# A change to a kernel

A Trainium2 kernel in raw Bass. Each change is traced through the code before it is run; then its result is given, and at the end why.

## The inputs

From the reference program:

~~~python
D_MODEL = 2048
BATCH = 1
SEQ = 256
DEPTH = 1
CHUNK = 64
HEAD_DIM = 64
N_HEADS_SWA = 16
N_KV_SWA = 4
N_HEADS_FOX = 16
WINDOW = 128
WINDOW_CHUNKS = WINDOW // CHUNK
Q_BLOCK = 128
ROPE_THETA = 10000.0
D_FF = 5632
CONV_W = 3
EPS = 1e-5
NEG_INF = -1e30
MIX_WIDTH = (N_HEADS_SWA + N_HEADS_FOX) * HEAD_DIM
SWA_Q = N_HEADS_SWA * HEAD_DIM
SWA_KV = N_KV_SWA * HEAD_DIM
FOX_W = N_HEADS_FOX * HEAD_DIM
IN_SPLITS = (SWA_Q, SWA_KV, SWA_KV, FOX_W, FOX_W, FOX_W, N_HEADS_FOX)
IN_WIDTH = SWA_Q + 2 * SWA_KV + 3 * FOX_W + N_HEADS_FOX
kernel_name = "hymba_swa_sink_fox_convffn"
_drawn_inputs = setup_inputs
def setup_inputs(seed: int = 0) -> dict:
    key = jax.random.key(seed)
    ks = jax.random.split(key, 14)
    f32 = jnp.float32
    x = jax.random.normal(ks[0], (BATCH, SEQ, D_MODEL), f32)
    norm_mix = 1.0 + 0.02 * jax.random.normal(ks[1], (DEPTH, D_MODEL), f32)
    w_in = jax.random.normal(ks[2], (DEPTH, D_MODEL, IN_WIDTH), f32) * D_MODEL ** -0.5
    sinks = 0.5 * jax.random.normal(ks[3], (DEPTH, N_HEADS_SWA), f32)
    b_f = jax.random.uniform(ks[4], (DEPTH, N_HEADS_FOX), f32, 1.0, 5.0)
    w_o = jax.random.normal(ks[5], (DEPTH, MIX_WIDTH, D_MODEL), f32) * MIX_WIDTH ** -0.5
    norm_ffn = 1.0 + 0.02 * jax.random.normal(ks[6], (DEPTH, D_MODEL), f32)
    w_up = jax.random.normal(ks[7], (DEPTH, D_MODEL, 2 * D_FF), f32) * D_MODEL ** -0.5
    conv_w = jax.random.normal(ks[8], (DEPTH, CONV_W, 2 * D_FF), f32) * CONV_W ** -0.5
    conv_b = 0.01 * jax.random.normal(ks[9], (DEPTH, 2 * D_FF), f32)
    w_down = jax.random.normal(ks[10], (DEPTH, D_FF, D_MODEL), f32) * D_FF ** -0.5
    norm_final = 1.0 + 0.02 * jax.random.normal(ks[11], (D_MODEL,), f32)
    return {"x": x, "norm_mix": norm_mix, "w_in": w_in, "sinks": sinks, "b_f": b_f,
            "w_o": w_o, "norm_ffn": norm_ffn, "w_up": w_up, "conv_w": conv_w,
            "conv_b": conv_b, "w_down": w_down, "norm_final": norm_final}
def setup_inputs(seed=0):
    import zlib
    import numpy as np
    out = dict(_drawn_inputs(seed))
    spreads = {}
    factors = {'norm_mix': 5.78, 'sinks': 8.0, 'norm_ffn': 3.85, 'conv_b': 8.0, 'norm_final': 2.909}
    for name, (base, spread) in spreads.items():
        noise = np.random.default_rng([zlib.crc32(name.encode()), seed]).standard_normal(out[name].shape)
        drawn = base * np.exp(spread * noise) if base else spread * noise
        out[name] = __import__('jax').numpy.asarray(drawn.astype(out[name].dtype))
    for name, factor in factors.items():
        out[name] = (out[name] * factor).astype(out[name].dtype)
    return out
~~~

## The kernel

This version passes the check below. Parts that the changes do not touch are left out, as marked.

~~~python
import numpy as np
import concourse.bass as bass
from concourse import mybir
from contextlib import ExitStack
F32 = mybir.dt.float32
R32 = mybir.dt.float32r
ALU = mybir.AluOpType
ACT = mybir.ActivationFunctionType
AX = mybir.AxisListType
P = 128
D = 2048
S = 256
KB = D // P
MT = S // P
HD = 64
# ... lines 16 to 18 left out
FB = F // P
EPS = 1e-5
QSCALE = HD ** -0.5
COL_QA, COL_KA, COL_VA = 0, 1024, 1280
COL_QF, COL_KF, COL_VF, COL_F = 1536, 2560, 3584, 4608
RING = 4
WARM = 9
WARM_AGAIN = 6
LEAD = 3
TILE = 1024
VA_COLS = 256 + NH
SLOT = 4 * VA_COLS
QUADS = 4
UP_PAIRS = FB // 4
QUAD_STEPS = 8
UP_DVE_STEPS = 10
GROUPS = D // 512
DOWN_TILES = FB // 2
T_QUAD = 8
QUAD_TILES = 16
VALUE_TILES = tuple(range(12, 16))
T_WO = T_QUAD + QUADS * QUAD_TILES
PAIRS = KB // 2
T_UP = T_WO + GROUPS * PAIRS
UP_TILES = 8
T_DOWN = T_UP + UP_PAIRS * 2 * UP_TILES
OUT_CUTS = (0, 512, 1024, 1536, D)
LAST = RING
# ... lines 47 to 53 left out
def down_plan():
    plan = []
    for g in range(2):
        for i, (half, kt) in enumerate((half, kt) for half in range(2) for kt in PLAIN_KT):
            plan.append((g, "plain", half, kt))
            if i in SUMS_AFTER[g]:
                plan += [(g, "sums", part, SUM_KT[SUMS_AFTER[g].index(i)]) for part in range(4)]
# ... lines 61 to 64 left out
GROUP_END = [max(t for t, d in enumerate(DOWN) if d[0] == g) + 1 for g in range(2)]
SUMS_END = [max(t for t, d in enumerate(DOWN) if d[0] == g and d[1] == "sums") + 1 for g in range(2)]
def sums_index(t):
    return sum(1 for d in DOWN[:t] if d[1] == "sums" and d[2] == 0)
def raw_slot(t):
    return t % RING if t < 4 * RING else (t - 3 * RING) % (RING + EXTRA)
def raw_before(t):
    return [s for s in range(t) if raw_slot(s) == raw_slot(t)]
def slot_loads(t):
    slot = raw_slot(t)
    return (T_DOWN // RING * 16 + (32 if slot % 2 == 0 else 0) if slot < RING else 0) + 16 * (len(raw_before(t)) + 1)
# ... lines 76 to 78 left out
assert TSUMS % 2 == 0
def turn_tile(turn, k):
    first, last = T_WO - 10, T_DOWN - 2
    return first + (turn * TURN_DMAS + k) * (last - first) // (TSUM_TURNS * TURN_DMAS)
WO_ORDER = [(0, 0), (0, 1), (0, 2), (0, 4), (0, 5), (0, 6), (1, 0), (1, 1), (1, 2), (1, 4),
            (0, 3), (0, 7), (1, 5), (1, 6), (1, 3), (1, 7)] + [(n, p) for n in (2, 3) for p in range(PAIRS)]
WO_LAST = [max(s for s, (g, _) in enumerate(WO_ORDER) if g == n) for n in range(GROUPS)]
# ... lines 86 to 104 stand in the diff
DVE_NORM_A = 15
ACT_EXP = {15: 0, NEXT: 1}
DVE_NORM = {NEXT: 0, NEXT + 1: 1}
TURN_A = NEXT
OUT_A = TURN_A + LEAD + RING
TURN = {NEXT + 2: 0, NEXT + 3: 1}
PE_VALUES = NEXT + 5
EVACUATE = NEXT + 6
JOIN_VALUES = NEXT + 2
BIAS = 10
PARTED = (0, 2)
class Steps:
    def __init__(self, eng, sem):
        self.eng, self.sem, self.base, self.k, self.i, self.per = eng, sem, 0, 0, 0, 0
    def loop(self, i, first, per):
        self.base, self.k = self.base + self.k - first * per, 0
# ... lines 121 to 124 left out
    def done(self, ins):
        ins.then_inc(self.sem, 1)
        self.k += 1
    def wait(self):
        self.eng.wait_ge(self.sem, self.i * self.per + (self.base + self.k))
# ... lines 130 to 138 left out
def program(nc, x, norm_mix, w_in, sinks, b_f, w_o, norm_ffn, w_up, conv_w, conv_b, w_down, norm_final,
            ident_c, tri_c, mask_b_c, cos_c, sin_c, out):
    ctx = ExitStack()
    with ctx:
# ... lines 143 to 146 left out
        def sem(name):
            return ctx.enter_context(nc.semaphore(name))
        raw = sb("raw", [P, RING, SLOT])
        split = sb("split", [P, RING, 2, SLOT], R32)
        hi, lo = split[:, :, 0], split[:, :, 1]
        nat = sb("nat", [P, MT, D])
        act_at = sbuf.cursor
        act_split = sb("act_split", [P, KB, 2, S], R32)
        act_hi, act_lo = act_split[:, :, 0], act_split[:, :, 1]
# ... lines 156 to 177 left out
        prob_t = sb("prob_t", [P, 2560])
# ... lines 179 to 205 left out
        moved = sb("moved", [P, 4, MT, SIDE, BLOCK])
# ... lines 207 to 241 left out
        d_w = [sem(f"d_w{i}") for i in range(RING + EXTRA)]
        t_done = [sem(f"t_done{i}") for i in range(2)]
        tsum_s = sem("tsum_s")
        d_x = [sem(f"d_x{i}") for i in range(4)]
        d_id, d_nrm, d_cnv, d_cst, d_tab, d_gf, d_out = (sem(n) for n in (
            "d_id", "d_nrm", "d_cnv", "d_cst", "d_tab", "d_gf", "d_out"))
        hi_done, lo_done, mm_done = sem("hi_done"), sem("lo_done"), sem("mm_done")
        hi_part, lo_part = sem("hi_part"), sem("lo_part")
        act_step, dve_step, pool_step = sem("act_step"), sem("dve_step"), sem("pool_step")
        cst_t, cst_c = sem("cst_t"), sem("cst_c")
        x_t, xhi, xlo = sem("x_t"), sem("xhi"), sem("xlo")
        d_bias = sem("d_bias")
        vf_s, trig_s = sem("vf_s"), sem("trig_s")
        half_s, kq_s, evac_d, evac_a = sem("half_s"), sem("kq_s"), sem("evac_d"), sem("evac_a")
        ones_s = sem("ones_s")
        rms1_root, rms1_done, diag_done, rms1_ps, r1b_done = (sem(n) for n in (
            "rms1_root", "rms1_done", "diag_done", "rms1_ps", "r1b_done"))
        f_abs, f_ln, nlf_s, fcum_ps, fcum_s, nft_ps, nft_s, nft_out, bias_s = (sem(n) for n in (
            "f_abs", "f_ln", "nlf_s", "fcum_ps", "fcum_s", "nft_ps", "nft_s", "nft_out",
            "bias_s"))
        tri_s, kta_s, swap_s, krope_s, nsink_s, quad_s, fq_s = (sem(n) for n in (
            "tri_s", "kta_s", "swap_s", "krope_s", "nsink_s", "quad_s", "fq_s"))
        va_s, never_s, sa_s, sf_s, maxa_s, expa_s, read_s, negmax_s, exp_s, proba_s, prob_s = (sem(n) for n in (
            "va_s", "never_s", "sa_s", "sf_s", "maxa_s", "expa_s", "read_s", "negmax_s", "exp_s", "proba_s", "prob_s"))
# ... lines 266 to 271 stand in the diff
            "s_fp", "shi_s", "slo_s", "first_s", "comb_s"))
        z_s, zsq_s, z_tot, z_root, z_rms, fin_a, fin_d, part_s, last_s = (sem(n) for n in (
            "z_s", "zsq_s", "z_tot", "z_root", "z_rms", "fin_a", "fin_d", "part_s", "last_s"))
        t13_dram = nc.dram_tensor("t13_dram", (TSUMS, P, TILE), F32).ap()
        t42_dram = nc.dram_tensor("t42_dram", (TSUMS, P, TILE), F32).ap()
        nft_dram = nc.dram_tensor("nft_dram", (NH, S), F32).ap()
        r2_dram = nc.dram_tensor("r2_dram", (MT, SIDE, BLOCK), F32).ap()
        win = w_in[0].rearrange("(t c p) n -> t p c n", p=P, c=4)
        wo = w_o[0].rearrange("(t c p) n -> t p c n", p=P, c=2)
# ... lines 281 to 284 left out
        def wide(t, slot):
            return t[:, slot, 0:TILE].rearrange("p (c n) -> p c n", c=2)
        def down_raw(t):
            return raw[:, raw_slot(t)] if raw_slot(t) < RING else (raw_4, raw_5)[raw_slot(t) - RING]
        def act_both(k):
            return act_split[:, k].rearrange("p a n -> p (a n)")
        def side_by_side(slot):
            return split[:, slot].rearrange("p a n -> p (a n)")[:, 0:2 * TILE].rearrange("p (c a n) -> p c a n", c=4, a=2)
        def with_gates(t, slot):
            return t[:, slot].rearrange("p (c n) -> p c n", c=4)
        flat = prob[:]
        rows = flat[:, D:D + 5 * P].rearrange("p (j n) -> p j n", j=5)
        prob_a = flat[:, 0:1024].rearrange("p (i n) -> p i n", i=8)
# ... lines 298 to 304 stand in the diff
        ss1 = small[:, 2:4]
        root1 = small[:, 4:6]
        r1c = small[:, 6:8]
        ss3 = small[:, 8:16].rearrange("p (m g) -> p m g", m=2)
        part3 = small[:, 16:18]
        root3 = small[:, 18:20]
# ... lines 311 to 314 left out
        r2_block, r2_rows = conv_o[:, 1, 0, 0:BLOCK], conv_o[:, 0, 0, 0:BLOCK]
        r2c = r2_block[:, 0:MT]
        g1 = cst[:, 0:KB]
        g2 = cst[:, KB:2 * KB]
# ... lines 319 to 322 left out
        def _(sp):
            def load_x(c):
                for m in range(MT):
                    sp.dma_start(nat[:, m, c * 512:(c + 1) * 512],
                                 x[0, m * P:(m + 1) * P, c * 512:(c + 1) * 512]).then_inc(d_x[c], 16)
            def load(t, slot, dst, src):
                sp.wait_ge(lo_done, t - (RING - 1))
                sp.dma_start(dst, src).then_inc(d_w[slot], 16)
            def blocks_out(q):
                sp.wait_ge(ta_s, q + 1)
                for a in range(SIDE):
                    sp.dma_start(flat[:, a * 256:(a + 1) * 256],
                                 prob_t[a * BLOCK:(a + 1) * BLOCK, 0:1024].rearrange("p (b x) -> p b x", b=SIDE)).then_inc(d_pa, 16)
            def attention(s, q):
                if s == OUT_A:
                    blocks_out(q)
            def load_unit(j, n, col, attend):
                for kt in range(4):
                    load(j * QUAD_TILES + (T_QUAD + 4 * n + kt), kt, narrow(raw, kt), win[kt][:, :, bass.ds(col, 256)])
                    if attend:
                        attention(4 * n + kt + NEXT, j - 1)
            for kt in range(4):
                va_slot, ka_slot = 2 * kt % RING, (2 * kt + 1) % RING
                if kt == 0:
                    load_x(0)
                    sp.dma_start(rows[0:KB, 0], norm_mix.rearrange("a (b p) -> (a b) p", p=P)).then_inc(d_nrm, 16)
                if 2 * kt >= RING:
                    sp.wait_ge(lo_done, 2 * kt - (RING - 1))
                sp.dma_start(with_gates(raw, va_slot)[:, :, 0:256], win[kt][:, :, COL_VA:COL_VA + 256]).then_inc(d_w[va_slot], 16)
                sp.dma_start(with_gates(raw, va_slot)[:, :, 256:VA_COLS], win[kt][:, :, COL_F:COL_F + NH]).then_inc(d_w[va_slot], 16)
                if 2 * kt >= RING:
                    sp.wait_ge(lo_done, 2 * kt + 1 - (RING - 1))
                sp.dma_start(narrow(raw, ka_slot), win[kt][:, :, COL_KA:COL_KA + 256]).then_inc(d_w[ka_slot], 16)
                if kt < 3:
                    load_x(kt + 1)
            for dst, src in ((cos_t[:], cos_c), (sin_t[:], sin_c), (tri_f[:], tri_c), (mask_b[:], mask_b_c)):
                sp.dma_start(dst, src).then_inc(d_tab, 16)
            def quad(j, attend):
                for n, col in enumerate((COL_QA, COL_KF, COL_QF, COL_VF)):
                    load_unit(j, n, j * 256 + col, attend)
                    if n == 2:
                        sp.wait_ge(nft_out, 16)
                        sp.wait_ge(fcum_s, 1)
                        sp.wait_ge(trig_s, 2)
                        sp.dma_start(key_bias[:, bass.ds(j * 4, 4), P:384],
                                     nft_dram[bass.ds(j * 4, 4)].partition_broadcast(P)).then_inc(d_bias, 16)
# ... lines 369 to 382 stand in the diff
                elif raw_before(t):
                    sp.wait_ge(lo_done, T_DOWN + raw_before(t)[-1] + 1)
                else:
                    sp.wait_ge(glo_s, UP_PAIRS)
                dst = down_raw(t)[:, 0:TILE]
                if kind == "plain" or part == 0:
                    sp.dma_start(dst.rearrange("p (c n) -> p c n", c=2),
                                 wdn[kt][:, :, (2 * g + part) * 512:(2 * g + part + 1) * 512]).then_inc(d_w[raw_slot(t)], 16)
                elif part == 1:
                    sp.dma_start(dst[:, 512:TILE], wdn[kt][:, 1, (2 * g + 1) * 512:(2 * g + 2) * 512]).then_inc(d_w[raw_slot(t)], 16)
                else:
                    j = sums_index(t - part)
                    sp.wait_ge(tsum_s, j + 1)
                    sp.dma_start(dst, (t13_dram, t42_dram)[part - 2][j]).then_inc(d_w[raw_slot(t)], 16)
            for m in range(MT):
                for k in (1, 0, 2, 3):
                    if k == 0 and m == 1:
                        continue
                    if k == 0:
                        sp.wait_ge(fin_a, 1)
                    else:
                        sp.wait_ge(fin_d, 3 * m + k)
                    cols = slice(OUT_CUTS[k], OUT_CUTS[k + 1])
                    sp.dma_start(out[0, m * P:(m + 1) * P, cols], nat[:, m, cols]).then_inc(d_out, 16)
            sp.wait_ge(d_out, 128)
        @block.gpsimd
        def _(pool):
            pool.memset(ones[:], 1.0).then_inc(ones_s, 1)
            pool.wait_ge(d_x[1], 32)
            for j in range(3):
                pool.dma_start(rows[0:2 * FB, 1 + j], conv_w[0, j].rearrange("(b p) -> b p", p=P)).then_inc(d_cnv, 16)
            pool.dma_start(rows[0:2 * FB, 4], conv_b.rearrange("a (b p) -> (a b) p", p=P)).then_inc(d_cnv, 16)
# ... lines 415 to 480 left out
        def _(act):
            act.dma_start(ident[:], ident_c).then_inc(d_id, 16)
            act.dma_start(rows[KB:2 * KB, 0], norm_ffn.rearrange("a (b p) -> (a b) p", p=P)).then_inc(d_nrm, 16)
            st = Steps(act, act_step)
            def split_hi(t, slot, paired=False):
                act.wait_ge(d_w[slot], (t - slot) * (16 // RING) + (48 if slot % 2 == 0 else 16))
                act.wait_ge(mm_done, t - (RING - 1))
# ... lines 488 to 492 left out
            def split_hi_early(t):
                slot, n = t % RING, SLOT if t % 2 == 0 else TILE
                act.wait_ge(d_w[slot], (t // RING + 1) * (32 if t % 2 == 0 else 16))
                if t >= RING:
                    act.wait_ge(mm_done, t - (RING - 1))
                act.activation(hi[:, slot, 0:n], raw[:, slot, 0:n], ACT.Copy).then_inc(hi_done, 1)
# ... lines 499 to 502 left out
            def input_hi(c):
                act.wait_ge(x_t, c // 2 + 1)
                act.activation(act_hi[:, c], x_banks[c][:, 0:S], ACT.Copy, scale=g1[:, c:c + 1]).then_inc(xhi, 1)
# ... lines 506 to 512 left out
            act.activation(cst[:, 0:2 * KB], pj[:, 3, 0:2 * KB], ACT.Copy).then_inc(cst_c, 1)
# ... lines 514 to 541 left out
            def cross_half(pair, dst):
                act.activation(dst[:], pj[:, 2 * pair:2 * pair + 2, S:2 * S], ACT.Copy).then_inc(half_s, 1)
            def values():
                act.activation(vf[:, 0], pj[:, 2, S:2 * S], ACT.Copy, scale=r1c[:, 0:1])
                act.activation(vf[:, 1], pj[:, 3, S:2 * S], ACT.Copy, scale=r1c[:, 1:2]).then_inc(evac_a, 1)
            act.wait_ge(pad_s, 1)
            st.wait()
            act.activation(root1, ss1, ACT.Sqrt, bias=eps, scale=1.0 / D).then_inc(rms1_root, 1)
# ... lines 550 to 564 left out
            act.activation(r1b[:], sc_ps[:, 0, 0:S], ACT.Copy).then_inc(r1b_done, 1)
            def attention(s, q):
                if s == SOFTMAX:
                    act.wait_ge(maxa_s, q + 1)
                    for i in range(8):
                        act.activation(prob_a[:, i], sc_a[:, i], ACT.Exp, bias=stat_a[:, 0, i:i + 1],
                                       accum_out=stat_a[:, 1, i:i + 1])
                    act.activation(stat_a[:, 3], stat_a[:, 2], ACT.Exp).then_inc(expa_s, 1)
                if s in ACT_EXP:
                    p = ACT_EXP[s]
                    act.wait_ge(negmax_s, q * 2 + (p + 1))
                    for t, (c0, c1) in enumerate(((0, 128), (128, 384))):
                        for h in range(2):
                            pr = prob_f[:, p, h, c0:c1]
                            ins = act.activation(pr, pr, ACT.Exp, bias=stat_f[:, p, 0, 2 * t + h:2 * t + h + 1],
                                                 accum_out=stat_f[:, p, 1, 2 * t + h:2 * t + h + 1])
                    ins.then_inc(exp_s, 1)
                if s in TURN:
                    p = TURN[s]
                    act.wait_ge(pt_ps, q * 2 + (p + 1))
                    act.activation(turned_f[:, p], tr_ps[:, :, 0:384], ACT.Copy).then_inc(pt_s, 1)
                if s == EVACUATE:
                    for n, chunk in enumerate((0, 8)):
                        act.wait_ge(pv_s, q * 2 + (n + 1))
                        act.activation(mix_hi[:, bass.ds(q * 2 + chunk, 2), :].rearrange("p a n -> p (a n)"), tr_ps[:, n],
                                       ACT.Copy).then_inc(mixhi_s, 1)
            def quad(j, attend):
                for s in range(QUAD_TILES):
# ... lines 593 to 600 left out
                    split_hi(j * QUAD_TILES + (T_QUAD + s + LEAD), (s + LEAD) % RING, s + LEAD in VALUE_TILES)
# ... lines 602 to 608 left out
                    if attend:
                        attention(s + NEXT, j - 1)
# ... lines 611 to 613 left out
                    elif s == 2:
                        act.wait_ge(krope_s, 1)
                        for h in range(2):
                            for e in range(2):
                                act.activation(kta[h * 64:h * 64 + 64, e::2, :], qa[e * 64:e * 64 + 64],
                                               ACT.Copy).then_inc(kta_s, 1)
                    elif s == 1:
                        act.wait_ge(nft_ps, 1)
                        act.activation(nft[:], sc_ps[0:NH, 1, 0:S], ACT.Copy).then_inc(nft_s, 1)
                        act.wait_ge(fcum_ps, 1)
                        act.activation(fcum[:].rearrange("p a n -> p (a n)"), tr_ps[:, 0, 0:MT * NH], ACT.Copy,
                                       scale=-1.0).then_inc(fcum_s, 1)
                        act.wait_ge(evac_a, 1)
                        act.activation(va[0:64, 1], va[64:128, 0], ACT.Copy).then_inc(va_s, 1)
                        act.activation(va[64:128, 1], va[0:64, 2], ACT.Copy).then_inc(va_s, 1)
                        act.wait_ge(cst_t, 2)
                        act.activation(cst[:, 2 * KB:384], tr_ps[:, 1, 128:480], ACT.Copy).then_inc(cst_c, 1)
                    elif s == 3:
                        act.activation(small[:, 24:25], eps, ACT.Exp)
                    attention(s, j)
# ... lines 634 to 637 left out
            with act.Fori(1, QUADS) as j:
                quad(j, True)
            def y_squares(n):
                if n > 0:
                    act.wait_ge(ysq_s, MT * n)
                for m in range(MT):
                    act.wait_ge(y_s, 2 * n + m + 1)
# ... lines 645 to 666 stand in the diff
                if s == 5:
                    act.wait_ge(r2_out, 16 * SIDE)
                    act.dma_start(r2b[:], r2_dram.rearrange("m a i -> (m a i)").partition_broadcast(P)).then_inc(d_r2, 16)
            def move_blocks(j, v, first, last, tiles_done):
                act.wait_ge(mm_done, tiles_done)
                if not (isinstance(j, int) and 2 * j + v == 0):
                    act.wait_ge(u_s, step_of(j, v, 2, 0))
# ... lines 674 to 680 stand in the diff
                if pair == 0 and v == 1 and not (isinstance(j, int) and j == 0):
                    act.wait_ge(glo_s, j)
                for w in range(2 * pair, 2 * pair + 2):
                    act.activation(conv_o[:, v, w], ub[:, w, 2:S + 2], ACT.Identity, scale=tap(2, j * 4 + (w + v * FB)),
                                   bias=tap(3, j * 4 + (w + v * FB))).then_inc(c0_s, 1)
            def silu_gate(j):
                act.wait_ge(conv_s, j * 8 + 4)
                gate = conv_o[:, 0].rearrange("p w n -> p (w n)")
                act.activation(gate, gate, ACT.Silu).then_inc(silu_s, 1)
            def gated_hi(j):
                act.wait_ge(gated_s, j + 1)
                act.activation(g_hi[:, bass.ds(j * 4, 4), :].rearrange("p a n -> p (a n)"),
                               conv_o[:, 1].rearrange("p w n -> p (w n)"), ACT.Copy).then_inc(ghi_s, 1)
            def finish(j, v, s):
                if s in MOVES:
                    ins = move_blocks(j, v, *MOVES[s], step_of(j, v, UP_TILES, T_UP + UP_TILES))
                    if MOVES[s][1] == SIDE * SIDE:
# ... lines 698 to 700 left out
            def up_step(j, v, first):
                for s in range(UP_TILES):
                    split_hi(step_of(j, v, UP_TILES, T_UP + s + LEAD), (s + LEAD) % RING)
                    if v == 1:
                        finish(j, 0, s)
                        if s == 1 and not first:
                            gated_hi(j - 1)
                    elif not first:
                        finish(j - 1, 1, s)
                        if s == 4:
# ... lines 711 to 717 stand in the diff
            with act.Fori(1, UP_PAIRS) as j:
                up_step(j, 0, False)
                up_step(j, 1, False)
            def squares(n):
                if n > 0:
                    act.wait_ge(zsq_s, n)
                for m in range(MT):
                    act.wait_ge(z_s, 2 * n + (m + 5))
                    ins = act.activation(z_gain[:, m], nat[:, m, n * 512:(n + 1) * 512], ACT.Square,
                                         accum_out=ss3[:, m, n:n + 1])
                ins.then_inc(zsq_s, 1)
            def down_hi(t):
                slot = t % RING
                g, kind, part, kt = DOWN[t]
                c0 = 512 if kind == "sums" and part == 1 else 0
                act.wait_ge(d_w[raw_slot(t)], slot_loads(t))
                act.wait_ge(mm_done, T_DOWN + t - (RING - 1))
                act.activation(hi[:, slot, c0:TILE], down_raw(t)[:, c0:TILE], ACT.Copy).then_inc(hi_done, 1)
            def sums_hi(q):
                act.wait_ge(s_fp, 4 * q + 4)
                act.activation(s_hi[:, q], sums[:, 0:384], ACT.Copy)
                act.activation(g_hi[:, 2 * SUM_KT[q], P:2 * P], sums[:, 384:512], ACT.Copy).then_inc(shi_s, 1)
            last_step = (UP_PAIRS - 1, 1)
            half = SIDE * SIDE // 2
            for t in range(DOWN_END):
                if t == 6:
                    act.activation(small[:, 24:25], eps, ACT.Sqrt)
                if t + LEAD < DOWN_END:
                    down_hi(t + LEAD)
# ... lines 747 to 750 left out
                if t == 1:
                    silu_gate(UP_PAIRS - 1)
                if t in (3, 4):
                    conv_first(*last_step, t - 3)
                if t == 7:
                    gated_hi(UP_PAIRS - 1)
                if 0 < t < GROUP_END[0] - SUMS_AHEAD and DOWN[t + SUMS_AHEAD][:3] == (0, "sums", 0):
                    sums_hi(sums_index(t + SUMS_AHEAD))
                for g in range(2):
                    if t == SUMS_END[g]:
# ... lines 761 to 763 left out
                        act.activation(sums_of[g], p1, ACT.Copy).then_inc(first_s, 1)
                if t == SUMS_END[1]:
                    squares(0)
                if t == SUMS_END[1] + 1:
                    squares(1)
                if t == SUMS_END[1] + 3:
                    squares(2)
            act.wait_ge(part_s, 1)
            for m in range(MT):
                act.wait_ge(z_s, 2 * 3 + m + 5)
                act.activation(gfin[:, m * 512:(m + 1) * 512], nat[:, m, 3 * 512:D], ACT.Square, accum_out=ss3[:, m, 3:4]).then_inc(zsq_s, 1)
                act.wait_ge(zsq_s, 4 + m)
                act.activation(root3[:, m:m + 1], ss3[:, m, 3:4], ACT.Sqrt, bias=part3[:, m:m + 1],
                               scale=1.0 / D).then_inc(z_root, 1)
                act.wait_ge(z_rms, m + 4)
                act.activation(nat[:, m, 0:OUT_CUTS[1]], nat[:, m, 0:OUT_CUTS[1]], ACT.Copy,
                               scale=r3[:, m:m + 1]).then_inc(fin_a, 1)
            act.wait_ge(fin_a, 2)
            act.dma_start(out[0, P:2 * P, 0:OUT_CUTS[1]], nat[:, 1, 0:OUT_CUTS[1]]).then_inc(d_out, 16)
        @block.vector
        def _(dve):
            st = Steps(dve, dve_step)
            def split_lo(t, slot, paired=False):
                dve.wait_ge(hi_done, t + 1)
                if paired:
                    both = side_by_side(slot)
                    dve.tensor_tensor(both[:, :, 1], narrow(raw, slot), both[:, :, 0].bitcast(F32),
# ... lines 791 to 795 left out
            def split_lo_part(t, c):
                if c == 3:
                    dve.wait_ge(hi_done, t + 1)
                else:
                    dve.wait_ge(hi_part, 3 * PARTED.index(t) + c + 1)
# ... lines 801 to 803 left out
            def input_lo(c):
                dve.wait_ge(xhi, c + 1)
                dve.scalar_tensor_tensor(act_lo[:, c], x_banks[c][:, 0:S], g1[:, c:c + 1],
                                         act_hi[:, c].bitcast(F32), ALU.mult, ALU.subtract).then_inc(xlo, 1)
# ... lines 808 to 839 left out
            def join_halves(pair, dst, n):
                dve.wait_ge(half_s, n)
                dve.tensor_tensor(dst[:], dst[:], pj[:, 2 * pair:2 * pair + 2, 0:S], ALU.add).then_inc(evac_d, 1)
# ... lines 843 to 871 left out
            def turn_quarters():
                rows = flat[:, 0:1024].rearrange("p (k i b) -> p b k i", k=8, b=SIDE)
                cols = prob_t[:, 0:1024].rearrange("p (b k i) -> p b k i", k=8, b=SIDE)
                dve.transpose(cols, rows).then_inc(ta_s, 1)
            def attention(s, q):
# ... lines 877 to 885 left out
                for p in range(2) if s == SOFTMAX else ():
# ... lines 887 to 890 left out
                    for t, (c0, c1) in enumerate(((0, 128), (128, 384))):
                        for h in range(2):
                            i = 2 * p + h
                            ins = dve.scalar_tensor_tensor(prob_f[:, p, h, c0:c1], fox_banks[p][h][:, c0:c1],
                                                           fq[:, t, i:i + 1], bias[:, i, c0:c1], ALU.add, ALU.add)
                    ins.then_inc(read_s, 1)
                    dve.wait_ge(read_s, q * 2 + (p + 1))
                    for t, (c0, c1) in enumerate(((0, 128), (128, 384))):
                        ins = dve.tensor_reduce(stat_f[:, p, 0, 2 * t:2 * t + 2], prob_f[:, p, :, c0:c1], AX.X, ALU.max,
# ... lines 900 to 912 left out
                if s in DVE_NORM:
# ... lines 914 to 917 left out
                    for t, (c0, c1) in enumerate(((0, 128), (128, 384))):
                        pr = prob_f[:, p, :, c0:c1]
                        ins = dve.tensor_tensor(pr, pr, stat_f[:, p, 2, 2 * t:2 * t + 2].unsqueeze(2).broadcast_to([P, 2, c1 - c0]),
# ... lines 921 to 927 left out
                if s == EVACUATE:
                    for n, chunk in enumerate((0, 8)):
# ... lines 930 to 933 left out
            def quad(j, attend):
                for s in range(QUAD_TILES):
                    if s in (8, 12):
                        pair, dst, scale = (1, kf, 1.0) if s == 8 else (0, qf, QSCALE)
                        join_halves(pair, dst, j * 3 + (3 if s == 8 else 4))
                        dve.scalar_tensor_tensor(dst[:], dst[:], scale, r1b[:].unsqueeze(1).broadcast_to([P, 2, S]), ALU.mult,
                                                 ALU.mult).then_inc(kq_s, 1)
                    split_lo(j * QUAD_TILES + (T_QUAD + s + LEAD), (s + LEAD) % RING, s + LEAD in VALUE_TILES)
# ... lines 942 to 951 left out
                    if attend:
                        attention(s + NEXT, j - 1)
# ... lines 954 to 963 left out
                    attention(s, j)
            quad(0, False)
            with dve.Fori(1, QUADS) as j:
                st.loop(j, 1, QUAD_STEPS)
                quad(j, True)
                st.end(QUADS)
            def make_y(n):
# ... lines 971 to 992 stand in the diff
                attention(s + NEXT, QUADS - 1)
# ... lines 994 to 1004 stand in the diff
                    dve.wait_ge(ysq_s, MT * GROUPS)
                    dve.tensor_reduce(tot2, ss2, AX.X, ALU.add).then_inc(y2_tot, 1)
                if s == 2:
                    dve.wait_ge(y2_root, 1)
                    dve.wait_ge(r2_s, 1)
                    dve.reciprocal(r2c, root2).then_inc(r2_s, 1)
                    dve.wait_ge(r2_s, 2)
                    dve.transpose(r2_rows, r2_block).then_inc(r2_s, 1)
            def turn_moved(j, v):
# ... lines 1014 to 1016 left out
                st.done(dve.transpose(ub[:, :, 2:S + 2], moved[:].rearrange("p w m a i -> p w (m a i)")))
            def scale_rows():
                st.wait()
                for pair in range(2):
                    rows = ub[:, 2 * pair:2 * pair + 2, 2:S + 2]
                    dve.tensor_tensor(rows, rows, r2b[:].unsqueeze(1).broadcast_to([P, 2, S]), ALU.mult).then_inc(u_s, 1)
            def conv_rest(j, v, pair):
                for w in range(2 * pair, 2 * pair + 2):
# ... lines 1025 to 1028 left out
                for w in range(2 * pair, 2 * pair + 2):
# ... lines 1030 to 1034 left out
                dve.tensor_tensor(conv_o[:, 1], conv_o[:, 0], conv_o[:, 1], ALU.mult).then_inc(gated_s, 1)
            def gated_lo(j):
                dve.wait_ge(ghi_s, j + 1)
                dve.tensor_tensor(g_lo[:, bass.ds(j * 4, 4), :].rearrange("p a n -> p (a n)"),
                                  conv_o[:, 1].rearrange("p w n -> p (w n)"),
                                  g_hi[:, bass.ds(j * 4, 4), :].rearrange("p a n -> p (a n)").bitcast(F32),
                                  ALU.subtract).then_inc(glo_s, 1)
# ... lines 1042 to 1050 stand in the diff
                start = first and v == 0
                for s in range(UP_TILES):
                    if not start:
                        if s == 4:
                            turn_moved(p, b)
                            if first:
                                dve.wait_ge(d_r2, 16)
                            scale_rows()
                        if s == 0 and v == 1 and not first:
# ... lines 1060 to 1062 left out
                    split_lo(step_of(j, v, UP_TILES, T_UP + s + LEAD), (s + LEAD) % RING)
                    if start:
                        first_tile(s)
                    else:
                        if s in (6, 7):
                            conv_rest(p, b, s - 6)
                        if s == 1 and v == 1 and not first:
# ... lines 1070 to 1072 left out
            with dve.Fori(1, UP_PAIRS) as j:
# ... lines 1074 to 1076 left out
                st.end(UP_PAIRS)
            def down_lo(t):
                slot = t % RING
                g, kind, part, kt = DOWN[t]
                c0 = 512 if kind == "sums" and part == 1 else 0
                dve.wait_ge(hi_done, T_DOWN + t + 1)
                dve.tensor_tensor(lo[:, slot, c0:TILE], down_raw(t)[:, c0:TILE], hi[:, slot, c0:TILE].bitcast(F32),
# ... lines 1084 to 1107 left out
            def combine(g, step):
                whole, sums = wholes[g], sums_of[g]
                c11, c21, c12, c22 = [nat[:, m, (2 * g + n) * 512:(2 * g + n + 1) * 512] for n in range(2) for m in range(2)]
# ... lines 1111 to 1138 left out
            def make_z(n, m):
                cols = nat[:, m, n * 512:(n + 1) * 512]
                dve.tensor_tensor(cols, (p3, p8)[m], cols, ALU.add).then_inc(z_s, 1)
            def gain(n):
                dve.wait_ge(zsq_s, n + 1)
                for m in range(MT):
                    ins = dve.tensor_tensor(nat[:, m, n * 512:(n + 1) * 512], nat[:, m, n * 512:(n + 1) * 512],
                                            gfin[:, n * 512:(n + 1) * 512], ALU.mult)
                ins.then_inc(z_rms, 1)
            def move_blocks(first, last):
# ... lines 1149 to 1155 stand in the diff
                if t == 2:
                    dve.wait_ge(moved_d, half)
                if t == 2:
                    turn_moved(UP_PAIRS - 1, 1)
                if t > 0 and t + SUMS_AHEAD < GROUP_END[0] and DOWN[t + SUMS_AHEAD][:3] == (0, "sums", 0):
                    add_values(sums_index(t + SUMS_AHEAD))
                if t > 0 and t + SUMS_AHEAD - 1 < GROUP_END[0] and DOWN[t + SUMS_AHEAD - 1][:3] == (0, "sums", 0):
                    sums_lo(sums_index(t + SUMS_AHEAD - 1))
                if t + LEAD < DOWN_END:
                    down_lo(t + LEAD)
# ... lines 1166 to 1169 left out
                if t in (4, 5):
                    conv_rest(UP_PAIRS - 1, 1, t - 4)
                if t == 6:
                    gate(UP_PAIRS - 1)
                if t == 7:
                    gated_lo(UP_PAIRS - 1)
# ... lines 1176 to 1195 left out
            for m in range(MT):
# ... lines 1197 to 1199 left out
                st.done(dve.tensor_tensor(z_gain[:, m], nat[:, m, 3 * 512:D], gfin[:, 3 * 512:D], ALU.mult))
# ... lines 1201 to 1204 left out
                for c0, c1 in zip(OUT_CUTS[1:3], OUT_CUTS[2:4]):
                    dve.tensor_scalar(nat[:, m, c0:c1], nat[:, m, c0:c1], r3[:, m:m + 1], None, ALU.mult).then_inc(fin_d, 1)
                dve.wait_ge(zsq_s, 4 + m)
                dve.tensor_scalar(nat[:, m, 3 * 512:D], z_gain[:, m], r3[:, m:m + 1], None, ALU.mult).then_inc(fin_d, 1)
        @block.tensor
        def _(pe):
# ... lines 1211 to 1216 left out
            def turn_x_pair(pr):
                pe.wait_ge(d_x[pr // 2], 32)
                for c in (2 * pr, 2 * pr + 1):
                    if c >= 4:
                        pe.wait_ge(xlo, c - 3)
                    for m in range(MT):
                        ins = pe.transpose(x_banks[c][:, m * P:(m + 1) * P], nat[:, m, c * P:(c + 1) * P], ident[:])
                ins.then_inc(x_t, 1)
            for pr in range(2):
                turn_x_pair(pr)
                if pr == 0:
                    pe.wait_ge(d_nrm, 32)
                    pe.transpose(pj[:, 3, 0:2 * KB], rows[0:2 * KB, 0, :], ident[0:2 * KB, 0:2 * KB]).then_inc(cst_t, 1)
# ... lines 1230 to 1246 left out
            def tokens(t, slot, kt, first, scores_ready):
                pe.wait_ge(lo_done, t + 1)
                both = side_by_side(slot)
                for c in range(4):
                    for m in range(MT):
                        k, bank, rows = 4 * kt + c, pj[:, 2 + m], slice(m * P, (m + 1) * P)
# ... lines 1253 to 1259 left out
            def values_and_gates(kt):
# ... lines 1261 to 1264 left out
                for c in range(4):
                    k = 4 * kt + c
                    pe.wait_ge(xlo, k + 1)
                    if t in PARTED:
                        if c == 3:
                            pe.wait_ge(lo_done, t + 1)
                        else:
                            pe.wait_ge(lo_part, 3 * PARTED.index(t) + c + 1)
# ... lines 1273 to 1300 left out
            def scores_a():
                for g, chunks, keys in ((0, (0, 3), (0, 128)), (1, (1, 2), (0, 64))):
                    for p in range(2):
                        for c in range(2):
                            for h in range(2):
                                half, c0 = slice(h * HD, (h + 1) * HD), g * 256 + p * P
# ... lines 1307 to 1321 left out
            def values_a(q):
                pe.wait_ge(d_pa, q * PARTS_A + PARTS_A)
# ... lines 1324 to 1344 left out
            def attention(s, q):
                if s in TURN:
                    p = TURN[s]
                    pe.wait_ge(prob_s, q * 2 + (p + 1))
                    if p == 1:
                        pe.wait_ge(pt_s, q * 2 + 1)
                    for h in range(2):
                        for c in range(3):
                            ins = pe.transpose(tr_ps[:, h, c * P:(c + 1) * P], prob_f[:, p, h, c * P:(c + 1) * P], ident[:])
                    ins.then_inc(pt_ps, 1)
                if s == PE_VALUES:
                    values_a(q)
                    values_fox(q)
# ... lines 1358 to 1409 left out
            for s, (n, pair) in enumerate(WO_ORDER):
                if s == WO_FIRST[0]:
                    pe.wait_ge(expa_s, QUADS)
                if s == WO_FIRST[1]:
                    pe.wait_ge(evac_d, 3 * QUADS + 1)
                    pe.wait_ge(vf_s, QUADS)
                    pe.wait_ge(read_s, 2 * QUADS)
                if s in WO_FIRST[2:]:
                    pe.wait_ge(y_s, 2 * n - 2)
                if (n, pair) == (0, QUADS - 1):
                    pe.wait_ge(mixlo_s, 2 * QUADS - 1)
                if (n, pair) == (0, 2 * QUADS - 1):
                    pe.wait_ge(mixlo_s, 2 * QUADS)
                pe.wait_ge(lo_done, T_WO + s + 1)
# ... lines 1424 to 1431 left out
            def up_step(j, v, first):
                if not first:
                    pe.wait_ge(moved_s, step_of(j, v, 1, -1))
                elif v == 1:
                    pe.wait_ge(y_s, MT * GROUPS)
                for s in range(UP_TILES):
                    if first and v == 0:
                        pe.wait_ge(ylo_s, 2 * s + 2)
# ... lines 1440 to 1452 left out
            def down_mm(bank, a_hi, a_lo, slot, c, start):
                cols = slice(c * 512, (c + 1) * 512)
                return mm3(bank, a_hi, a_lo, hi[:, slot, cols], lo[:, slot, cols], start=start)
            def down(t, tiles):
                g, kind, half, kt = DOWN[t]
                for c in range(2):
                    for m in tiles:
                        b, cols = 2 * kt + c, slice(m * P, (m + 1) * P)
                        bank = ((p2, p4), (p3, p8))[half][m]
                        first = kt == 0 and c == 0 and (half, m) != (1, 0)
# ... lines 1463 to 1486 left out
            for t in range(DOWN_END - LAST):
# ... lines 1488 to 1492 left out
                if DOWN[t][1:3] == ("sums", 0) and kt == SUM_KT[0]:
                    if g == 0:
                        pe.wait_ge(moved_s, 2 * UP_PAIRS)
                        pe.wait_ge(moved_d, SIDE * SIDE // 2)
# ... lines 1497 to 1499 left out
                if g == 0 and kind == "sums" and part == 1:
                    pe.wait_ge(slo_s, SUM_KT.index(kt) + 1)
# ... lines 1502 to 1542 left out
~~~

## The check

Each version is built for the chip and then run in the instruction-level simulator with its race detector on. The run must end, and the outputs must be finite and agree with the reference within bounds. A version can fail by a data race, a semaphore race, a deadlock, NaN or inf, wrong values, a read of memory that it has not written, or a refusal by the build. The simulator fills memory that was never written with NaN and refuses most reads of bytes that still belong to an earlier tile.

## Change 1, to the kernel above

~~~diff
--- before.py
+++ after.py
@@ -86,19 +86,14 @@
 WO_FIRST = [min(s for s, (g, _) in enumerate(WO_ORDER) if g == n) for n in range(GROUPS)]
 BLOCK = 32
 SIDE = P // BLOCK
-TURN_TILES = (5, 5, 5, 4)
-SQUARES_DONE = SIDE * SIDE
-PARTS_A = 16 * SIDE
+PARTS_A = PARTS_Y = 16 * SIDE
 WO_TILES = len(WO_ORDER)
 MOVES = {0: (0, 5), 1: (5, 9), 2: (9, 13), 3: (13, SIDE * SIDE)}
 SUMS_AHEAD = 6
 def step_of(j, v, per, c):
     return j * (2 * per) + (v * per + c)
-def squares_of(n, s):
-    after = s - WO_LAST[n]
-    if not 0 <= after < TURN_TILES[n]:
-        return ()
-    return range(after * SQUARES_DONE // TURN_TILES[n], (after + 1) * SQUARES_DONE // TURN_TILES[n])
+Y_TURNED = 4
+Y_OUT = LEAD + RING
 NEXT = QUAD_TILES
 PE_SCORES = 13
 SOFTMAX = 14
@@ -266,6 +261,7 @@
         pt_ps, pt_s, ta_s, d_pa, pv_s, mixhi_s, mixlo_s = (sem(n) for n in ("pt_ps", "pt_s", "ta_s", "d_pa", "pv_s", "mixhi_s", "mixlo_s"))
         y_s, yturn_s, yhi_s, ylo_s, ysq_s, y2_tot, y2_root, r2_s, r2_out, d_r2 = (sem(n) for n in (
             "y_s", "yturn_s", "yhi_s", "ylo_s", "ysq_s", "y2_tot", "y2_root", "r2_s", "r2_out", "d_r2"))
+        d_y = [sem(f"d_y{i}") for i in range(2)]
         pad_s, moved_s, moved_d, u_s, c0_s, conv_s, silu_s, gated_s, ghi_s, glo_s = (sem(n) for n in (
             "pad_s", "moved_s", "moved_d", "u_s", "c0_s", "conv_s", "silu_s", "gated_s", "ghi_s", "glo_s"))
         s_fp, shi_s, slo_s, first_s, comb_s = (sem(n) for n in (
@@ -298,7 +294,7 @@
         prob_f = flat[:, 1024:2560].rearrange("p (a b n) -> p a b n", a=2, b=2)
         turned_a = flat[:, 0:1024].rearrange("p (a h g x) -> p a h g x", a=SIDE, h=2, g=2)
         turned_f = prob_t[:, 1024:2560].rearrange("p (a b n) -> p a b n", a=2, b=2)
-        y_turned = [flat[:, i * 1024:(i + 1) * 1024].rearrange("p (k n) -> p k n", k=4) for i in range(2)]
+        y_turned = [flat[:, i * 1024:(i + 1) * 1024].rearrange("p (a k x) -> p k a x", a=SIDE, k=4) for i in range(2)]
         vq = flat[:, 2688:2880].rearrange("p (k n) -> p k n", k=3)
         sc_a = sc_ps[:].rearrange("p h (i n) -> p (h i) n", i=4)
         eps = small[:, 0:1]
@@ -369,14 +365,29 @@
             quad(0, False)
             with sp.Fori(1, QUADS) as j:
                 quad(j, True)
-            for s, (n, pair) in enumerate(WO_ORDER):
-                load(T_WO + s, s % RING, wide(raw, s % RING), wo[pair][:, :, n * 512:(n + 1) * 512])
-                attention(s + NEXT, QUADS - 1)
-            with sp.Fori(0, UP_PAIRS) as j:
+            def y_out(s):
+                if s in WO_LAST:
+                    n = WO_LAST.index(s)
+                    sp.wait_ge(yturn_s, n + 1)
+                    for a in range(SIDE):
+                        c0 = n % 2 * 1024 + a * 256
+                        sp.dma_start(flat[:, c0:c0 + 256],
+                                     prob_t[a * BLOCK:(a + 1) * BLOCK, n % 2 * 1024:(n % 2 + 1) * 1024].rearrange(
+                                         "p (b x) -> p b x", b=SIDE)).then_inc(d_y[n % 2], 16)
+            def up_loads(j, first):
                 for v in range(2):
                     for kt in range(UP_TILES):
                         load(step_of(j, v, UP_TILES, T_UP + kt), kt % RING, wide(raw, kt % RING),
                              wup[kt][:, :, bass.ds(j * 512 + v * F, 512)])
+                        if first and v == 0:
+                            y_out(WO_TILES + kt - Y_OUT)
+            for s, (n, pair) in enumerate(WO_ORDER):
+                load(T_WO + s, s % RING, wide(raw, s % RING), wo[pair][:, :, n * 512:(n + 1) * 512])
+                attention(s + NEXT, QUADS - 1)
+                y_out(s - Y_OUT)
+            up_loads(0, True)
+            with sp.Fori(1, UP_PAIRS) as j:
+                up_loads(j, False)
             for t, (g, kind, part, kt) in enumerate(DOWN):
                 if t < RING:
                     sp.wait_ge(lo_done, T_DOWN + t - (RING - 1))
@@ -645,22 +656,22 @@
                     act.activation(ysq[:, m], nat[:, m, n * 512:(n + 1) * 512], ACT.Square,
                                    accum_out=ss2[:, m, n:n + 1]).then_inc(ysq_s, 1)
             def y_hi_turned(n):
-                act.wait_ge(yturn_s, n + 1)
+                act.wait_ge(d_y[n % 2], (n // 2 + 1) * PARTS_Y)
                 for b in range(4):
                     k = 4 * n + b
-                    act.activation(act_hi[:, k], y_turned[n % 2][:, b], ACT.Copy, scale=g2[:, k:k + 1]).then_inc(yhi_s, 1)
+                    act.activation(act_hi[:, k].rearrange("p (a x) -> p a x", a=SIDE), y_turned[n % 2][:, b], ACT.Copy, scale=g2[:, k:k + 1]).then_inc(yhi_s, 1)
             for s, (n, pair) in enumerate(WO_ORDER):
                 split_hi(T_WO + s + LEAD, (s + LEAD) % RING)
                 attention(s + NEXT, QUADS - 1)
                 if s in WO_LAST:
                     y_squares(WO_LAST.index(s))
-                if s - TURN_TILES[0] in WO_LAST:
-                    y_hi_turned(WO_LAST.index(s - TURN_TILES[0]))
+                if s - Y_TURNED in WO_LAST:
+                    y_hi_turned(WO_LAST.index(s - Y_TURNED))
             def root_of_squares(s):
                 if s == 1:
                     act.wait_ge(y2_tot, 1)
                     act.activation(root2, tot2, ACT.Sqrt, bias=eps, scale=1.0 / D).then_inc(y2_root, 1)
-                if s == 2:
+                if s == 3:
                     act.wait_ge(r2_s, 3)
                     for a in range(SIDE):
                         act.dma_start(r2_dram[:, a], r2_rows[a * BLOCK:a * BLOCK + MT]).then_inc(r2_out, 16)
@@ -674,7 +685,7 @@
                 for i in range(first, last):
                     a, b = divmod(i, SIDE)
                     rows = up_banks[v][a * BLOCK:(a + 1) * BLOCK].rearrange("p m (w b i) -> p m w b i", w=4, b=SIDE)[:, :, :, b]
-                    ins = act.activation(moved[b * BLOCK:(b + 1) * BLOCK, :, :, a].rearrange("p w m i -> p m w i"), rows, ACT.Copy)
+                    ins = act.activation(moved[b * BLOCK:(b + 1) * BLOCK, :, a % 2, a // 2::2].rearrange("p w m i -> p m w i"), rows, ACT.Copy)
                 return ins
             def conv_first(j, v, pair):
                 act.wait_ge(u_s, step_of(j, v, 2, pair + 1))
@@ -711,7 +722,7 @@
                             silu_gate(j - 1)
                     else:
                         root_of_squares(s)
-                        if s + 1 == TURN_TILES[-1]:
+                        if s + 1 == Y_TURNED:
                             y_hi_turned(GROUPS - 1)
             up_step(0, 0, True)
             up_step(0, 1, True)
@@ -971,22 +982,21 @@
                 for m in range(MT):
                     cols = nat[:, m, n * 512:(n + 1) * 512]
                     dve.tensor_tensor(cols, wo_banks[n % 2][m], cols, ALU.add).then_inc(y_s, 1)
-            def turn_squares(n, squares):
+            def turn_y(n):
                 dve.wait_ge(y_s, 2 * n + 2)
-                for i in squares:
-                    a, b = divmod(i, SIDE)
-                    rows = nat[a * BLOCK:(a + 1) * BLOCK, :, n * 512:(n + 1) * 512].rearrange(
-                        "p m (k b i) -> p m k b i", k=4, b=SIDE)[:, :, :, b]
-                    cols = y_turned[n % 2][b * BLOCK:(b + 1) * BLOCK].rearrange(
-                        "p k (m a i) -> p m k a i", m=MT, a=SIDE)[:, :, :, a]
+                for m in range(MT):
+                    rows = nat[:, m, n * 512:(n + 1) * 512].rearrange("p (k i b) -> p b k i", k=4, b=SIDE)
+                    cols = prob_t[:, n % 2 * 1024:(n % 2 + 1) * 1024].rearrange(
+                        "p (b k m i) -> p b k m i", b=SIDE, k=4, m=MT)[:, :, :, m]
                     ins = dve.transpose(cols, rows)
-                    if i == SQUARES_DONE - 1:
-                        ins.then_inc(yturn_s, 1)
+                ins.then_inc(yturn_s, 1)
             def y_lo_turned(n):
                 for b in range(4):
                     k = 4 * n + b
                     dve.wait_ge(yhi_s, k + 1)
-                    dve.scalar_tensor_tensor(act_lo[:, k], y_turned[n % 2][:, b], g2[:, k:k + 1], act_hi[:, k].bitcast(F32),
+                    dve.scalar_tensor_tensor(act_lo[:, k].rearrange("p (a x) -> p a x", a=SIDE),
+                                             y_turned[n % 2][:, b], g2[:, k:k + 1],
+                                             act_hi[:, k].rearrange("p (a x) -> p a x", a=SIDE).bitcast(F32),
                                              ALU.mult, ALU.subtract).then_inc(ylo_s, 1)
             for s, (n, pair) in enumerate(WO_ORDER):
                 split_lo(T_WO + s + LEAD, (s + LEAD) % RING)
@@ -994,11 +1004,9 @@
                 if s in WO_LAST:
                     dve.wait_ge(mm_done, T_WO + s + 1)
                     make_y(n)
-                for g in range(GROUPS):
-                    if squares_of(g, s):
-                        turn_squares(g, squares_of(g, s))
-                if s - TURN_TILES[0] in WO_LAST:
-                    y_lo_turned(WO_LAST.index(s - TURN_TILES[0]))
+                    turn_y(n)
+                if s - Y_TURNED in WO_LAST:
+                    y_lo_turned(WO_LAST.index(s - Y_TURNED))
             def root_of_squares(s):
                 if s == 0:
                     dve.memset(r2_block, 0.0).then_inc(r2_s, 1)
@@ -1042,9 +1050,7 @@
             def first_tile(s):
                 if s == 0:
                     st.done(dve.memset(ub[:, :, 0:2], 0.0))
-                if squares_of(GROUPS - 1, WO_TILES + s):
-                    turn_squares(GROUPS - 1, squares_of(GROUPS - 1, WO_TILES + s))
-                if s + 1 == TURN_TILES[-1]:
+                if s + 1 == Y_TURNED:
                     y_lo_turned(GROUPS - 1)
             def up_step(j, v, first):
                 p, b = (j, 0) if v == 1 else (j - 1, 1)
@@ -1149,7 +1155,7 @@
                 for i in range(first, last):
                     a, b = divmod(i, SIDE)
                     rows = up_banks[1][a * BLOCK:(a + 1) * BLOCK].rearrange("p m (w b i) -> p m w b i", w=4, b=SIDE)[:, :, :, b]
-                    dve.tensor_copy(moved[b * BLOCK:(b + 1) * BLOCK, :, :, a].rearrange("p w m i -> p m w i"), rows).then_inc(moved_d, 1)
+                    dve.tensor_copy(moved[b * BLOCK:(b + 1) * BLOCK, :, a % 2, a // 2::2].rearrange("p w m i -> p m w i"), rows).then_inc(moved_d, 1)
             half = SIDE * SIDE // 2
             dve.wait_ge(mm_done, T_DOWN)
             for t in range(DOWN_END):
~~~

### Trace

1. The hunks in order:
   - Constants: `PARTS_Y` = 64, `Y_TURNED = 4`, `Y_OUT = LEAD + RING` = 7. `TURN_TILES`, `SQUARES_DONE` and `squares_of` go.
   - New semaphores `d_y[0..1]`.
   - `y_turned` becomes a view of `flat` as (a k x), read as k, a, x.
   - SP: `y_out` DMAs copy `prob_t` to `flat`. The first up pair is unrolled as `up_loads(0, True)`.
   - ACT: `y_hi_turned` waits on `d_y`. The r2 store moves from s == 2 to s == 3. `moved` is indexed `a % 2, a // 2::2`.
   - DVE: `turn_y` writes `prob_t`, `y_lo_turned` uses 3-D views, `first_tile` loses its squares, and the tail `move_blocks` takes the new `moved` index.

2. Layout of the turned y. `turn_y` reads `"p (k i b) -> p b k i"`, so the feature is 128k + 4i + b. The Trainium skill says the Vector transpose works in 32×32 blocks. Hence `prob_t[32a+i, b, k, m, t]` = y[token 128m+32a+t, feature 128k+4i+b]. For fixed a, the DMA walks source p, b, x into 128 destination partitions 4i+b, which is the feature within k, with 256 columns k, m, t. So `flat[f, 256a + 64k + 32m + t]` holds y for that token. The view (a k x), x = 64, puts it in `act_hi[:, k]` at column 64a + 32m + t. The two m passes write 2·4·4·32 = 1024 columns, all of them. No part of the DMA's source is left unwritten.

3. Is the token order now wrong? Columns are no longer 128m + 32a + t. The up matmul takes columns in two 128-wide halves M: M = a//2, and the partition block is A = 2(a%2) + m. `move_blocks` for block A must therefore place bank half M at m = A%2, a = 2M + A//2. The new index is `moved[..., a % 2, a // 2::2]` with a meaning A, whose two entries are A//2 and A//2 + 2. Trials:
   - A=0: m 0, slots 0 and 2.
   - A=1: m 1, slots 0 and 2.
   - A=3: m 1, slots 1 and 3.

   All agree. The ACT and DVE copies carry the same index, so `"p w (m a i)"` in `turn_moved` is natural token order again, matching `r2b` stored as (m a i). The values come out right.

4. Are the 16 (A, b) writes of `moved` still disjoint between ACT and DVE in the tail? Each A owns one m and two slots: 0 → (0; 0,2), 1 → (1; 0,2), 2 → (0; 1,3), 3 → (1; 1,3). They do not overlap.

5. `WO_LAST`: group 0 sits at 0–5, 10, 11, group 1 ends at 15, then 23 and 31. Are the old contents of `prob_t` and `flat` finished at s = 11? `make_y(0)` follows `dve.wait_ge(mm_done, T_WO + s + 1)`. The PE takes (0, 7) only after `mixlo_s` 2·QUADS, which follows `values_a` (it waits for all of `d_pa`) and the fox values. So the blocks_out DMAs, the `turned_f` reads and the `prob_f` reads precede `turn_y(0)`. `y_out` waits on `yturn_s` and so inherits this for `flat`.

6. Reuse of the halves. `turn_y(2)` at s = 23 overwrites `prob_t[:, 0:1024]`, which y_out 0 reads. On the DVE, `y_lo_turned(0)` ran at s = 15 behind `yhi_s`, and ACT raised that after `d_y[0]` ≥ 64, so the DMAs had landed. `turn_y(3)` at 31 follows `y_lo_turned(1)` at 19 likewise. The DMA for n = 2 overwrites `flat[:, 0:1024]` after `yturn_s` ≥ 3. This comes from a DVE instruction behind the `y_lo_turned(0)` reads, and that function had waited for ACT's reads. The skill describes the VectorE queue as strict FIFO. That closes the overwrite.

7. `d_y` counts: `d_y[0]` takes 4·16 = 64 for n = 0 and reaches 128 for n = 2. Could the second batch meet the wait for 64? It is issued only after `yturn_s` 3, which is behind ACT's first wait through `yhi_s`. The same holds for `d_y[1]` with n = 1 and 3. Each wait needs the full total of its batch, as the skill requires of DMA semaphores.

8. Deadlock. SP at s = 18 issues load T_WO+18, then y_out(11) waits for `yturn_s` 1. That load waited for `lo_done` T_WO+15, which the DVE gives in step 11 just before `make_y(0)`. `make_y(0)` needs only tiles through 11. ACT at step 15 does `split_hi(T_WO+18)`, already loaded, before waiting on `d_y[0]`; `y_squares(1)` needs `make_y(1)`, reachable with loads through 18. Then:
   - n = 1: SP 22, DVE 15, ACT 19, which needs tile 22.
   - n = 2: SP 30, DVE 23, ACT 27.
   - n = 3: kt = 6, since 32 + 6 − 7 = 31. ACT at up s = 3 splits T_UP+6, already loaded, then waits for `d_y[1]` ≥ 128.

   The PE's first six up tiles need `ylo_s` ≤ 12, given by groups 0–2, so `mm_done` T_UP+3 for that split is reachable. No cycle appears.

9. The r2 store at s == 3 still waits on `r2_s` 3, and the s == 5 step still waits for all of `r2_out`. The DVE's own call of `root_of_squares` is in omitted lines. Its step 2 needs `y2_root` from ACT s = 1, which does not depend on the moved store. The later store now stands behind the s == 3 split, and nothing that this split waits for depends on the store.

10. Legality. The transpose has the same form as `turn_quarters`: three free dims, 32 elements innermost. `y_out` has the same shape as `blocks_out`, with leading source dim 32 and unit-step partitions. The activation and `scalar_tensor_tensor` see [128, 4, 64] on both sides, and the stepped slice is like `e::2`. The new float32r view is same-size bitcast. Unrolling SP's j = 0 covers 0, then 1..UP_PAIRS−1, every pair once. Two more semaphores leave the named list under the 256 on the core, of which some are reserved.

11. Does anything else live in `prob_t` while it stays live until the n = 3 DMA? The definitions of `ysq`, `ub` and the allocation cursor are in omitted lines, unchanged by this diff. The printed uses of `prob_t` are only attention, closed in step 5. `ub`'s memset at first_tile s = 0 would matter only if it shared that memory, and no printed line shows that.

12. No fault follows from the printed lines. The riskiest new access is `turn_y(2)` overwriting `prob_t` under the n = 0 DMA, closed by `act.wait_ge(d_y[n % 2], ...)` through `yhi_s`. The column permutation is undone by the `moved` index. The remaining doubt is hidden aliasing of `prob_t`, so a pass is the forecast.

Verdict before the run: it passes the check (chance of passing: 82 in 100).

### Result

The version passed the check. It also gave the right result on a Trainium2 chip.

## Why change 1 passed

A near version failed with a semaphore race:

~~~text
SemaphoreRace: SP (I-391) increments semaphore 182:d_y from 64 to 80 and is not ordered after Activation (I-1793)'s wait for it >= 64, which can be met by SP (I-378) (incremented it to 16), SP (I-379) (incremented it to 32), SP (I-380) (incremented it to 48), SP (I-381) (incremented it to 64) and also by SP (I-379) (incremented it to 32), SP (I-380) (incremented it to 48), SP (I-381) (incremented it to 64) and this update: on hardware the wait may pass after either.
~~~

From that version to this one:

~~~diff
--- before.py
+++ after.py
@@ -260,6 +260,7 @@
             "va_s", "never_s", "sa_s", "sf_s", "maxa_s", "expa_s", "read_s", "negmax_s", "exp_s", "proba_s", "prob_s"))
         pt_ps, pt_s, ta_s, d_pa, pv_s, mixhi_s, mixlo_s = (sem(n) for n in ("pt_ps", "pt_s", "ta_s", "d_pa", "pv_s", "mixhi_s", "mixlo_s"))
-        y_s, yturn_s, d_y, yhi_s, ylo_s, ysq_s, y2_tot, y2_root, r2_s, r2_out, d_r2 = (sem(n) for n in (
-            "y_s", "yturn_s", "d_y", "yhi_s", "ylo_s", "ysq_s", "y2_tot", "y2_root", "r2_s", "r2_out", "d_r2"))
+        y_s, yturn_s, yhi_s, ylo_s, ysq_s, y2_tot, y2_root, r2_s, r2_out, d_r2 = (sem(n) for n in (
+            "y_s", "yturn_s", "yhi_s", "ylo_s", "ysq_s", "y2_tot", "y2_root", "r2_s", "r2_out", "d_r2"))
+        d_y = [sem(f"d_y{i}") for i in range(2)]
         pad_s, moved_s, moved_d, u_s, c0_s, conv_s, silu_s, gated_s, ghi_s, glo_s = (sem(n) for n in (
             "pad_s", "moved_s", "moved_d", "u_s", "c0_s", "conv_s", "silu_s", "gated_s", "ghi_s", "glo_s"))
@@ -373,5 +374,5 @@
                         sp.dma_start(flat[:, c0:c0 + 256],
                                      prob_t[a * BLOCK:(a + 1) * BLOCK, n % 2 * 1024:(n % 2 + 1) * 1024].rearrange(
-                                         "p (b x) -> p b x", b=SIDE)).then_inc(d_y, 16)
+                                         "p (b x) -> p b x", b=SIDE)).then_inc(d_y[n % 2], 16)
             def up_loads(j, first):
                 for v in range(2):
@@ -656,5 +657,5 @@
                                    accum_out=ss2[:, m, n:n + 1]).then_inc(ysq_s, 1)
             def y_hi_turned(n):
-                act.wait_ge(d_y, (n + 1) * PARTS_Y)
+                act.wait_ge(d_y[n % 2], (n // 2 + 1) * PARTS_Y)
                 for b in range(4):
                     k = 4 * n + b
~~~

The turned y now reaches `flat` by DMA, four DMAs of 16 per group, and two groups' batches can be in flight close together. `y_out` for n = 1 waits only for `yturn_s` 2, which `turn_y(1)` gives without any wait on ACT having passed its wait for group 0.

In the near version all groups raise one `d_y`, and ACT waits `act.wait_ge(d_y, (n + 1) * PARTS_Y)`, so for 64. The message names a fifth increment, SP I-391 from 64 to 80, that is not ordered after that wait. It is likely group 1's first DMA. Its increments can help fill the 64 while a DMA of group 0 has not landed. The skill page on DMA states this for two DMAs in flight that share a semaphore.

Here `then_inc(d_y[n % 2], 16)` and `(n // 2 + 1) * PARTS_Y` give each parity its own count. Group 2 raises `d_y[0]` only after `yturn_s` 3. `turn_y(2)` at s = 23 comes after `y_lo_turned(0)` at s = 15 on the DVE, which waits `yhi_s`, which ACT raises after its wait for 64. Group 3 is held the same way at s = 31 behind s = 19. The rule comes from the message and the skill page.

The trace in hindsight. The forecast was right. Step 7 decided it: it asked whether a second batch on one `d_y` can meet the wait for 64 and closed it through `yhi_s`; step 6 gave the same chain for the overwrites. Steps 2 to 4 recount correctly: the column order 64a + 32m + t is undone by the `moved` index `a % 2, a // 2::2`. Step 5's order at s = 11 and step 9's reason for the later store both hold. Step 11 rested on left-out allocation lines, and step 9 on the DVE's unseen call; the passing run settles both doubts. Step 12 named the overwrite as riskiest, while the near version failed on the count of its one `d_y`; step 7 covers that count here.

To carry over. When successive DMA batches signal one reader, check that no later batch on the same semaphore can be issued before the reader's wait for the earlier one has passed, unless it is ordered after all the increments of the earlier one; alternating semaphores by buffer is enough when reuse of a buffer is already ordered behind that reader.
